# A change to a kernel

A Trainium2 kernel in Tile. Each change is traced through the code before it is run; then its result is given, and at the end why.

## The inputs

From the reference program:

~~~python
D_MODEL = 2048
BATCH = 1
SEQ = 256
DEPTH = 1
MIX_WIDTH = D_MODEL
HEAD_DIM = 128
DSWA_HEADS = (MIX_WIDTH // 2) // HEAD_DIM
DSWA_CONFIGS = ((128, 1), (512, 4), (2048, 16))
ROT_DIM = HEAD_DIM // 4
ROPE_THETA = 500000.0
MLA_HEADS = (MIX_WIDTH // 2) // HEAD_DIM
Q_LORA_RANK = 512
KV_LORA_RANK = 512
QK_NOPE_DIM = 128
QK_ROPE_DIM = 64
V_HEAD_DIM = 128
D_FF = 4 * D_MODEL
Q_BLOCK = 128
NORM_EPS = 1e-6
NEG_INF = -1e30
A_WIDTH = DSWA_HEADS * HEAD_DIM
IN_SPLITS = (A_WIDTH, 2 * A_WIDTH, 3 * A_WIDTH,
             3 * A_WIDTH + Q_LORA_RANK,
             3 * A_WIDTH + Q_LORA_RANK + KV_LORA_RANK)
IN_COLS = 3 * A_WIDTH + Q_LORA_RANK + KV_LORA_RANK + QK_ROPE_DIM
OUT_ROWS = DSWA_HEADS * HEAD_DIM + MLA_HEADS * V_HEAD_DIM
kernel_name = "hybrid_dilated_swa_mla_sandwich"
_drawn_inputs = setup_inputs
def setup_inputs(seed: int = 0) -> dict:
    key = jax.random.key(seed)
    ks = jax.random.split(key, 16)
    f32 = jnp.float32
    def w(k, shape, fan_in):
        return jax.random.normal(k, shape, f32) * (fan_in ** -0.5)
    def gain(k, n):
        return 1.0 + 0.05 * jax.random.normal(k, (DEPTH, n), f32)
    x = jax.random.normal(ks[0], (BATCH, SEQ, D_MODEL), f32)
    offset = jax.random.randint(ks[1], (BATCH, 1), 0, 2048, dtype=jnp.int32)
    positions = offset + jnp.arange(SEQ, dtype=jnp.int32)[None, :]
    return {
        "x": x,
        "positions": positions,
        "norm_attn_pre": gain(ks[2], D_MODEL),
        "norm_attn_post": gain(ks[3], D_MODEL),
        "w_in": w(ks[4], (DEPTH, D_MODEL, IN_COLS), D_MODEL),
        "q_latent_norm": gain(ks[5], Q_LORA_RANK),
        "kv_latent_norm": gain(ks[6], KV_LORA_RANK),
        "w_uq": w(ks[7], (DEPTH, Q_LORA_RANK, MLA_HEADS * (QK_NOPE_DIM + QK_ROPE_DIM)), Q_LORA_RANK),
        "w_ukv": w(ks[8], (DEPTH, KV_LORA_RANK, MLA_HEADS * (QK_NOPE_DIM + V_HEAD_DIM)), KV_LORA_RANK),
        "w_out": w(ks[9], (DEPTH, OUT_ROWS, D_MODEL), OUT_ROWS),
        "norm_mlp_pre": gain(ks[10], D_MODEL),
        "norm_mlp_post": gain(ks[11], D_MODEL),
        "w_up": w(ks[12], (DEPTH, D_MODEL, D_FF), D_MODEL),
        "w_down": w(ks[13], (DEPTH, D_FF, D_MODEL), D_FF),
    }
def setup_inputs(seed=0):
    import zlib
    import numpy as np
    out = dict(_drawn_inputs(seed))
    spreads = {}
    factors = {}
    for name, (base, spread) in spreads.items():
        noise = np.random.default_rng([zlib.crc32(name.encode()), seed]).standard_normal(out[name].shape)
        drawn = base * np.exp(spread * noise) if base else spread * noise
        out[name] = __import__('jax').numpy.asarray(drawn.astype(out[name].dtype))
    for name, factor in factors.items():
        out[name] = (out[name] * factor).astype(out[name].dtype)
    return out
~~~

## The kernel

This version passes the check below. Parts that the changes do not touch are left out, as marked.

~~~python
import numpy as np
import concourse.bass as bass
import concourse.tile as tile
from concourse import mybir
from concourse.masks import make_identity
F32 = mybir.dt.float32
F32R = mybir.dt.float32r
I32 = mybir.dt.int32
BF16 = mybir.dt.bfloat16
AF = mybir.ActivationFunctionType
OP = mybir.AluOpType
PSUM = bass.MemoryType.PSUM
P = 128
D = 2048
S = 256
NB = S // P
KD = D // P
HA = 8
HB = 8
NOPE = 128
RB = 64
RA = 32
QR = 512
KVR = 512
FF = 4 * D
EPS = 1e-6
THETA = 500000.0
CONFIGS = ((128, 1), (512, 4), (2048, 16))
NEG = -1e30
SCALE_A = 128.0 ** -0.5
SCALE_B = float((NOPE + RB)) ** -0.5
CW = 1024
MAGIC = 1.5 * 2.0 ** 23
PI_LO = 3.1415925
# ... lines 35 to 52 left out
RAW_BUFS, W_BUFS, W_AHEAD, AHEAD_NORM = 5, 8, 6, 4
APART = (5, 7)
FINE = 6
X_PIECES = ((2, 1, 1), (3, 2, 2), (5, 4, 3), (8, 7, 3), (11, 10, 3), (14, 13, 3))
N_WARM = 8
B_ORDER = ("k0", "k1", "q0", "k2", "q1", "k3", "q2", "q3")
OUT_PIECES = ((0, 0, 512), (1, 0, 512), (2, 0, 512), (3, 0, 256), (3, 256, 256))
DA = (3.0, 0.5, 3.0, 3.0, 4.0, 3.0, 0.5)
DB = (2.5, 0.5, 2.0, 3.0, 3.0, 2.0)
D_PAIR, D_KR = 3.5, 10.0
D_X0, D_X, D_SS, D_TAB = 8.0, 3.0, 3.0, (14.0, 20.0)
D_NORM, D_HT, D_SECOND = 4.5, 1.5, 4.0
UP_STEP = 2.4
D_BACK, D_TURN, D_NEG, D_LO, D_ADD = 12.0, 8.0, 9.0, 2.0, 26.0
SUMS_AHEAD = 2
UP_PAIRS = [(), *[("ab", "ab2", "ab"), ("ab2", "ab", "ab2")] * 2, ("ab", "ab2", "ab"), ("ab2", "ab", "raw"),
            ("ab", "raw", "raw")]
def up_steps(first, *groups):
    steps = [("k", k) for k in first]
    for i, ks in enumerate(groups):
        steps += [("w", i)] + [("k", k) for k in ks]
    return steps
THREE = up_steps(range(6, 11), (11, 12), (13,), (14, 15))
UP_STEPS = [up_steps(range(16))] + [THREE] * 7
ST = 10 * 256
N_SEVEN = [sum(w == "w" for w, _ in steps) for steps in UP_STEPS]
DOWN_SEVEN = ((7, 9, 11, 13, 15, 19, 21, 23, 27, 29), range(3, 28, 2))
AWAY = range(3, 12, 2)
LATE = 10
SHARED = [k for k in DOWN_SEVEN[0] if k in DOWN_SEVEN[1]]
GT = FF // 512
DOWN_STEPS = [[s for kp in range(2 * GT)
               for s in ([("w", kp)] if kp in ws else [("k", 2 * kp), ("k", 2 * kp + 1)])] for ws in DOWN_SEVEN]
MM = 512 / 2400 + 0.0025
TR = 0.109
class Flow:
    def __init__(self):
        self.clock = 0.0
        self.chains = []
    def start(self, gen, delay=0.0):
        c = [self.clock + delay, gen]
        self.chains.append(c)
        return c
    def spend(self, us):
        self.clock += us
    def pump(self):
        while self.chains:
            c = min(self.chains, key=lambda c: c[0])
            if c[0] > self.clock:
                return
            self._step(c)
    def _step(self, c):
        try:
            c[0] = self.clock + next(c[1])
        except StopIteration:
            self.chains.remove(c)
    def until(self, reached):
        while not reached():
            c = min(self.chains, key=lambda c: c[0])
            self.clock = max(self.clock, c[0])
            self._step(c)
    def finish(self, *chains):
        self.until(lambda: not any(c in self.chains for c in chains))
class Weights:
    def __init__(self, nc, pool, split, bufs, ahead):
        self.nc, self.pool, self.split_fn = nc, pool, split
        self.bufs, self.limit, self.ahead = bufs, bufs, ahead
        self.specs, self.tiles, self.done = [], [], []
        self.first, self.after = {}, {}
    def plan(self, *spec):
        self.specs.append(spec)
        self.done.append(False)
        return len(self.specs) - 1
    def load(self, src, w, name):
        raw = self.pool.tile([P, CW], F32, tag="raw", bufs=RAW_BUFS, name=name)
        out = raw[:, :w]
        if len(src.shape) == 3:
            out = out.rearrange("p (k n) -> p k n", k=src.shape[1])
        self.nc.sync.dma_start(out=out, in_=src)
        return raw
    def emit(self, upto):
        upto = min(upto, self.done.index(False) + self.limit, len(self.specs))
        while len(self.tiles) < upto:
            i = len(self.tiles)
            spec = self.specs[i]
            make = len(spec) == 1
            for f in self.first.pop(i, ()):
                f()
            if not make:
                src, nk, n, g = (*spec, None)[:4]
                w = nk * n
                raw = self.load(src if len(src.shape) == 3 else src.rearrange("(k p) n -> p k n", p=P), w, f"raw{i}")
                for f in self.after.pop(i, ()):
                    f()
            hi = self.pool.tile([P, CW], F32R, tag="hi", bufs=self.bufs, name=f"hi{i}")
            lo = self.pool.tile([P, CW], F32R, tag="lo", bufs=self.bufs, name=f"lo{i}")
            if make:
                spec[0](hi, lo)
                self.tiles.append((hi, lo))
                continue
            def v(t):
                return t[:, :w].rearrange("p (k n) -> p k n", k=nk)
            cuts = [(o, min(o + 512, w)) for o in range(0, w, 512)] if i < FINE else [(0, w)]
            for o, e in cuts:
                self.split_fn(hi[:, o:e], lo[:, o:e], raw[:, o:e], g)
            self.tiles.append((v(hi), v(lo)))
    def get(self, i):
        self.emit(i + 1 + self.ahead)
        return self.tiles[i]
    def free(self, i):
        self.done[i] = True
class Chunk:
    def __init__(self, weights, src, c0, n, kpts, cuts=None, plan=True):
        self.n, self.cuts = n, cuts or [(0, n)]
        self.weights, self.src, self.c0, self.kpts = weights, src, c0, kpts
        self.tiles = []
        self.nk = sum(kpts)
        if plan:
            self.plan(len(kpts))
    def plan(self, n):
        for kp in self.kpts[len(self.tiles):len(self.tiles) + n]:
            k = sum(self.kpts[:len(self.tiles)])
            src = self.src[k * P:(k + kp) * P, self.c0:self.c0 + self.n]
            self.tiles.append((self.weights.plan(src, kp, self.n), k, kp))
class TwoChunk(Chunk):
    def __init__(self, weights, src, c0s):
        self.n, self.cuts, self.nk, self.tiles = 1024, [(0, 512), (512, 512)], KD, []
        two = src[:, c0s[0]:c0s[0] + 2048].rearrange("r (c n) -> r c n", c=2)[:, :, :512]
        for k in range(KD):
            rows = two[k * P:(k + 1) * P]
            if k == 0:
                self.split = [weights.plan(rows[:, c, :], 1, 512) for c in range(2)]
                self.tiles.append((self.split, k, 1))
            else:
                self.tiles.append((weights.plan(rows, 1, 1024), k, 1))
def layer(nc, tc, io):
    flow = Flow()
    def pool(name, side, **kw):
        return tc.alloc_tile_pool(name=name, bufs=1, side=side, **kw)
    con = pool("con", "left")
    spare_con = con.tile([P, 32], F32, name="spare_con")
    wp = pool("wp", "left")
    ps = tc.alloc_tile_pool(name="ps", bufs=1, space=PSUM)
    dram = tc.alloc_tile_pool(name="dram", bufs=1, space=bass.MemoryType.DRAM)
    turn = {}
    def bank(i, name):
        return ps.tile([P, 512], F32, tag=f"bank{i}", bufs=1, name=name)
    def next_bank(first, n, name):
        k = turn[first] = turn.get(first, -1) + 1
        return bank(first + k % n, name)
    def acc_bank(name):
        return next_bank(0, 4, name)
    def tp_bank(name):
        return next_bank(4, 2, name)
    def at_bank(name):
        return next_bank(6, 2, name)
    def mm(out, a, b, start, stop, cost=MM):
        nc.tensor.matmul(out, a, b, start=start, stop=stop)
        flow.spend(cost)
    def transpose(out, a):
        nc.tensor.transpose(out, a, ident)
        flow.spend(TR)
    def split(hi, lo, src, g=None):
        if g is not None:
            return split_gain(hi, lo, src, g)
        nc.scalar.activation(hi, src, AF.Copy)
        nc.vector.tensor_tensor(out=lo, in0=src, in1=hi.bitcast(F32), op=OP.subtract)
    def split_gain(hi, lo, src, g):
        nc.scalar.activation(hi, src, AF.Copy, scale=g)
        nc.vector.scalar_tensor_tensor(
            out=lo, in0=src, scalar=g, in1=hi.bitcast(F32), op0=OP.mult, op1=OP.subtract)
    def tok(t, k, b):
        return t[:, k, b * P:(b + 1) * P]
    weights = Weights(nc, wp, split, W_BUFS, W_AHEAD)
    gcol = con.tile([P, 8 + KD], F32, name="gcol")
    w_in, K2 = io["w_in"], [2] * (KD // 2)
    ch_a = {}
    for half in range(2):
        if not half:
            ch_a[0, "qk"] = TwoChunk(weights, w_in, (0, 1024))
        for i, nm in enumerate("qkv"):
            if half or nm == "v":
                ch_a[half, nm] = Chunk(weights, w_in, i * 1024 + half * 512, 512, K2)
    ch_ckv = Chunk(weights, w_in, 3 * 1024 + QR, KVR + RB, [1] * KD, [(0, 288), (288, 288)])
    ch_cq = Chunk(weights, w_in, 3 * 1024, QR, K2)
    ch_b = []
    for what in B_ORDER:
        pr = int(what[1])
        if what[0] == "k":
            ch_b.append((what, Chunk(weights, io["w_ukv"], pr * 512, 512, [2, 2])))
        else:
            ch_b.append((what, Chunk(weights, io["w_uq"], pr * 384, 384, [2, 2])))
    ch_o = [Chunk(weights, io["w_out"], n * 512, 512, K2, plan=False) for n in range(4)]
    for n, m in ((0, 6), (1, 6), (0, 2), (1, 2), (2, 8), (3, 8)):
        ch_o[n].plan(m)
    def up_weight(j, k):
        return io["w_up"][k * P:(k + 1) * P, j * CW:(j + 1) * CW]
    late = {}
    def seven(load, targets):
        st, tt, H = {}, nc.vector.tensor_tensor, 512
        def fetch():
            ab = st["ab"] = load()
            st["a"], st["b"] = [ab[:, :CW], ab[:, CW:]] if not isinstance(ab, list) else ab
        def sums():
            ab, a, b = st["ab"], st["a"], st["b"]
            t, u = st["t"], st["u"] = targets()
            if not isinstance(ab, list):
                two = [x.rearrange("p (k n) -> p k n", n=H) for x in (t, ab)]
                tt(out=two[0], in0=two[1][:, 0:2, :], in1=two[1][:, 1:4:2, :], op=OP.add)
            else:
                for x, o in ((a, 0), (b, H)):
                    tt(out=t[:, o:o + H], in0=a[:, o:o + H], in1=x[:, H:], op=OP.add)
            tt(out=u[:, :H], in0=t[:, :H], in1=b[:, H:], op=OP.add)
            tt(out=u[:, H:], in0=u[:, :H], in1=b[:, :H], op=OP.add)
        def b11(hi, lo):
            split(hi[:, :H], lo[:, :H], st["a"][:, :H])
        return (fetch, sums), [b11] + [lambda hi, lo, n=n: split(hi, lo, st[n]) for n in "but"]
    def load_two(raw, queue, src):
        queue.dma_start(out=raw.rearrange("p (k n) -> p k n", k=2), in_=src.rearrange("(k p) n -> p k n", p=P))
        return raw
    def seven_up(j, kp):
        def load():
            if UP_PAIRS[j][kp] == "raw":
                return [weights.load(up_weight(j, 2 * kp + i), CW, f"raw_w{j}_{kp}{i}") for i in range(2)]
            return load_two(late[UP_PAIRS[j][kp]], nc.gpsimd if (j, kp) > (1, 0) else nc.sync,
                            io["w_up"][2 * kp * P:(2 * kp + 2) * P, j * CW:(j + 1) * CW])
        return seven(load, lambda: [late["up"].tile([P, CW], F32, tag="T", bufs=2, name=f"{n}{j}_{kp}") for n in "tu"])
    def down_sums(c, kp):
        q = late["st"][:, 2 * CW:2 * CW + 512]
        k = 2 * (kp % 2)
        four_sums(q, uT[kp // 2][:, k:k + 2, :].rearrange("p k s -> p (k s)"))
        left[c, kp] = q
    def down_parts(c, kp):
        st = dpl["dp"].tile([P, CW], F32R, tag="s", bufs=2, name=f"s{c}_{kp}")
        return st, [[st[:, w * 512 + i * P:w * 512 + (i + 1) * P] for w in range(2)] for i in range(4)]
    def down_split(c, kp):
        q = left[c, kp]
        st, left[c, kp] = down_parts(c, kp)
        split(st[:, :512], st[:, 512:], q)
        skeep[kp] = st
    def down_back(c, kp):
        st, left[c, kp] = down_parts(c, kp)
        nc.gpsimd.dma_start(out=st.bitcast(F32), in_=skeep[kp])
    def plan_seven(fetch_sums, fs, after, more=(), late_sums=0, last=()):
        at = max(len(weights.specs) - SUMS_AHEAD, after)
        fetch, sums = fetch_sums
        for n, f in (*more, (0, fetch), (-late_sums, sums), *((0, f) for f in last)):
            weights.first.setdefault(at - n, []).append(f)
        return [weights.plan(f) for f in fs], len(weights.specs)
    wide_u, after = [], 0
    for j in range(FF // CW):
        wide_u.append([])
        for what, k in UP_STEPS[j]:
            if what == "k":
                ts = [weights.plan(up_weight(j, k), 1, CW, *([gcol[:, 8 + k:9 + k]] if j < 2 or k >= 2 * max(N_SEVEN) else []))]
            else:
                ts, after = plan_seven(*seven_up(j, k), after, (), SUMS_AHEAD + 1 if not k and N_SEVEN[j - 1] else 0)
            wide_u[j].append((what, k, ts))
    def down_weight(c, k):
        return io["w_down"][k * P:(k + 1) * P, c * CW:(c + 1) * CW]
    def seven_down(c, kp):
        def load():
            n = DOWN_SEVEN[c].index(kp)
            raw = dpl["ab"]
            if n % 2:
                raw = late["u01" if c else "c"]
            return load_two(raw, nc.gpsimd if c or n > 1 else nc.sync, io["w_down"][2 * kp * P:(2 * kp + 2) * P, c * CW:(c + 1) * CW])
        return seven(load, lambda: [late["st"][:, i * CW:(i + 1) * CW] for i in range(2)])
    dpl, left, skeep, wide_d = {}, {}, {}, []
    for c in range(2):
        wide_d.append([])
        for what, k in DOWN_STEPS[c]:
            if what == "k":
                ts = [weights.plan(down_weight(c, k), 1, CW)]
            else:
                q, parts_q, back = [lambda c=c, k=k, f=f: f(c, k) for f in (down_sums, down_split, down_back)]
                more = {"last": (back,)} if c and k in SHARED else {"more": ((2, q), (1, parts_q))}
                ts, after = plan_seven(*seven_down(c, k), after, **more)
            wide_d[c].append((what, k, ts))
    def in_order(n, apart=(0, 0)):
        f, l = apart[0], n - apart[1]
        return ([(t, b) for b in range(NB) for t in range(f)] + [(t, b) for t in range(f, l) for b in range(NB)]
                + [(t, b) for b in range(NB) for t in range(l, n)])
    def proj(aT, chs, name, order=None, need=None, bank_of=None):
        accs = [[[(bank_of or acc_bank)(f"acc_{name}_{c}_{b}_{i}") for i in range(len(ch.cuts))] for b in range(NB)]
                for c, ch in enumerate(chs)]
        order = order or [(0, t, b) for t, b in in_order(len(chs[0].tiles))]
        left = {(c, b): len(ch.tiles) for c, ch in enumerate(chs) for b in range(NB)}
        uses = {}
        for c, t, b in order:
            ch = chs[c]
            i, k0, kp = ch.tiles[t]
            ws = [weights.get(x) for x in (i if isinstance(i, list) else [i])]
            i = i if isinstance(i, list) else [i]
            if need:
                need(k0 + kp - 1, b)
            if i[0] < FINE:
                hl = [(0, 0), (1, 0)], [(0, 1)]
            else:
                hl = [(0, 0), (0, 1), (1, 0)],
            for g, passes in enumerate(hl):
                for kk in range(kp):
                    k = k0 + kk
                    for j, (o, m) in enumerate(ch.cuts):
                        wt, o = (ws[j], 0) if len(ws) > 1 else (ws[0], o)
                        for p, (x, w) in enumerate(passes):
                            mm(accs[c][b][j][:, :m], tok(aT[x], k, b), wt[w][:, kk, o:o + m],
                               k == 0 and g == 0 and p == 0,
                               k == ch.nk - 1 and g == len(hl) - 1 and p == len(passes) - 1, MM * m / 512)
                    flow.pump()
            left[c, b] -= 1
            for x in i:
                uses[x] = uses.get(x, 0) + 1
                if uses[x] == NB:
                    weights.free(x)
            if not left[c, b]:
                yield c, b, accs[c][b]
    def rstd_of(ss, n, width, name, by=None):
        t = con.tile([P, n], F32, tag="rs_t", bufs=2, name=f"t_{name}")
        r = con.tile([P, n], F32, name=f"rstd_{name}")
        s, e = by or (1.0 / width, EPS)
        nc.vector.tensor_scalar(t, ss, s, e, op0=OP.mult, op1=OP.add)
        nc.gpsimd.tensor_tensor(out=r, in0=t, in1=neg_half.to_broadcast([P, n]), op=OP.pow)
        return r
    mix = pool("mix", "right")
    pa = pool("pa", "right")
    mixT = [mix.tile([P, HA + HB, S], F32R, name=f"mixT_{w}") for w in ("hi", "lo")]
    mix.tile([P, 64], F32, name="mix_pad")
    xT = [pa.tile([P, KD, S], F32R, name=f"xT_{w}") for w in ("hi", "lo")]
    pa.tile([P, 104], F32, name="pa_pad")
    neg_half = con.tile([P, 1], F32, name="neg_half")
    nc.gpsimd.memset(neg_half, -0.5)
    ident = con.tile([P, P], F32, name="ident")
    make_identity(nc, ident)
    warm = con.tile([P, 1], F32, name="warm")
    if N_WARM:
        zero = mix.tile([P, 512], BF16, name="zero")
        nc.vector.memset(zero, 0.0)
        wb = tp_bank("warm")
        for _ in range(N_WARM):
            nc.tensor.matmul(wb, zero[:, :P], zero, start=True, stop=True)
    def x_load(k0, nk):
        raw = wp.tile([P, CW], F32, tag="raw", bufs=RAW_BUFS, name=f"xraw{k0}")
        v = raw[:, :nk * (S + 1)].rearrange("p (k s) -> p k s", k=nk)
        nc.sync.dma_start(out=v, in_=io["xt"][k0 * P:(k0 + nk) * P, :].rearrange("(k p) s -> p k s", p=P))
        return v
    def x_piece(k0, nk):
        v = x_load(k0, nk)
        for kk in range(nk):
            k = k0 + kk
            split_gain(xT[0][:, k, :], xT[1][:, k, :], v[:, kk, :S], v[:, kk, S:S + 1])
    for i, k0, nk in X_PIECES:
        weights.first[i] = [lambda k0=k0, nk=nk: x_piece(k0, nk)]
    nc.scalar.activation(warm, neg_half, AF.Copy)
    x0 = x_load(0, 1)[:, 0]
    def x_first():
        nc.vector.tensor_scalar_mul(xT[0][:, 0, :], x0[:, :S], x0[:, S:])
        nc.vector.scalar_tensor_tensor(out=xT[1][:, 0, :], in0=x0[:, :S], scalar=x0[:, S:],
                                       in1=xT[0][:, 0, :].bitcast(F32), op0=OP.mult, op1=OP.subtract)
    weights.after[0] = [x_first]
    weights.emit(2)
    xs = [mix.tile([P, D], F32, name=f"x{b}") for b in range(NB)]
    cst = mix.tile([P, 704], F32, name="cst")
    freq, bias_a, bias_b = cst[:, 0:192], cst[:, 192:448], cst[:, 448:704]
    pos_i = con.tile([P, NB], I32, name="pos_i")
    trig = mix.tile([P, 2, NB, 96], F32, name="trig")
    ss0 = con.tile([P, NB], F32, name="ss0")
    ss0h = con.tile([P, NB, 2], F32, name="ss0h")
    rstd0 = []
    def prelude():
        yield D_X0
        nc.scalar.dma_start(out=gcol, in_=io["gains"])
        for pc in range(4):
            for b in range(NB):
                c = slice(pc * 512, (pc + 1) * 512)
                nc.sync.dma_start(out=xs[b][:, c], in_=io["x"][b * P:(b + 1) * P, c])
                yield D_X
        yield D_SS
        for b in range(NB):
            for pc in range(2):
                c = slice(pc * 1024, (pc + 1) * 1024)
                junk = pa.tile([P, 1024], BF16, tag="v", name=f"junk0_{b}{pc}")
                nc.scalar.activation(junk, xs[b][:, c], AF.Square, accum_out=ss0h[:, b, pc:pc + 1])
                yield 1.5
        nc.vector.reduce_sum(ss0, ss0h, axis=mybir.AxisListType.X)
        rstd0.append(rstd_of(ss0, NB, D, "pre"))
    def tables():
        yield D_TAB[0]
        nc.scalar.dma_start(out=pos_i, in_=io["pos"])
        nc.scalar.dma_start(out=cst, in_=io["consts"])
        yield D_TAB[1]
        pos_f = con.tile([P, NB], F32, name="pos_f")
        nc.vector.tensor_copy(pos_f, pos_i)
        ang = pa.tile([P, 2, NB, 96], F32, tag="qkT", bufs=2, name="ang")
        kk_ = pa.tile([P, 2, NB, 96], F32, tag="qkT", bufs=2, name="kk_")
        for w in range(2):
            for b in range(NB):
                nc.vector.tensor_scalar_mul(ang[:, w, b, :], freq[:, w * 96:(w + 1) * 96], pos_f[:, b:b + 1])
            nc.vector.tensor_scalar(kk_[:, w], ang[:, w], 1.0 / (2 * np.pi), 0.25 * w, op0=OP.mult, op1=OP.add)
        yield 1.0
        nc.vector.tensor_scalar(kk_, kk_, MAGIC, -MAGIC, op0=OP.add, op1=OP.add)
        for c in (C1, C2, C3):
            nc.vector.scalar_tensor_tensor(out=ang, in0=kk_, scalar=-c, in1=ang, op0=OP.mult, op1=OP.add)
        yield 1.0
        nc.vector.tensor_scalar_add(ang[:, 1], ang[:, 1], float(np.pi / 2))
        nc.vector.tensor_scalar(ang, ang, PI_LO, -PI_LO, op0=OP.min, op1=OP.max)
        yield 4.0
        nc.scalar.activation(trig, ang, AF.Sin)
    def rope(tmp_pool, dst, src, half, nh, first, name):
        w = 2 * half
        def table(i, lo, hi):
            return trig[:, i, :, first + lo:first + hi].unsqueeze(2).to_broadcast([P, NB, nh, hi - lo])
        t1 = tmp_pool.tile([P, NB, nh, w], F32, tag="rp1", bufs=1, name=f"rp1_{name}")
        t2 = tmp_pool.tile([P, NB, nh, w], F32, tag="rp2", bufs=1, name=f"rp2_{name}")
        nc.vector.tensor_tensor(out=t1, in0=src, in1=table(1, 0, w), op=OP.mult)
        nc.vector.tensor_tensor(out=t2[:, :, :, :half], in0=src[:, :, :, half:], in1=table(0, 0, half), op=OP.mult)
        nc.vector.tensor_tensor(out=t2[:, :, :, half:], in0=src[:, :, :, :half], in1=table(0, half, w), op=OP.mult)
        nc.vector.tensor_tensor(out=dst, in0=t1, in1=t2, op=OP.add)
    def softmax_pv(wk, dl, sc, bias, scale, v, head, name):
        s = wk.tile([P, 384], F32, tag="s", bufs=2, name=f"s_{name}")
        st = wk.tile([P, 8], F32, tag="st", bufs=3, name=f"st_{name}")
        spans = ((0, 128, bias[:, 128:256]), (128, 384, bias))
        for i, (a, e, m) in enumerate(spans):
            nc.vector.tensor_tensor_reduce(
                out=s[:, a:e], in0=sc[:, a:e], in1=m, op0=OP.add, op1=OP.max, scale=1.0,
                scalar=-3e38, accum_out=st[:, i:i + 1])
        nc.vector.tensor_scalar_mul(st[:, 2:4], st[:, 0:2], -scale)
        yield dl[2]
        for i, (a, e, m) in enumerate(spans):
            nc.scalar.activation(s[:, a:e], s[:, a:e], AF.Exp, bias=st[:, 2 + i:3 + i], scale=scale,
                                 accum_out=st[:, 4 + i:5 + i])
        yield dl[3]
        nc.vector.reciprocal(st[:, 6:8], st[:, 4:6])
        for i, (a, e, m) in enumerate(spans):
            nc.vector.tensor_scalar_mul(s[:, a:e], s[:, a:e], st[:, 6 + i:7 + i])
        yield dl[4]
        tp = tp_bank(f"pT_{name}")
        for c in range(3):
            transpose(tp[:, c * P:(c + 1) * P], s[:, c * P:(c + 1) * P])
        pT = wk.tile([P, 384], F32, tag="pT", bufs=2, name=f"pT_{name}")
        nc.scalar.activation(pT, tp[:, :384], AF.Copy)
        yield dl[5]
        o = at_bank(f"o_{name}")
        mm(o[:, :S], v[0], pT[:, :S], True, False, 2 * MM)
        mm(o[:, P:S], v[1], pT[:, S:384], False, True, MM)
        split(mixT[0][:, head, :], mixT[1][:, head, :], o[:, :S])
    def heads_a(qkv, half, hs, after):
        while any(c in flow.chains for c in after):
            yield 0.5
        for h in hs:
            nm = f"a{half}{h}"
            tp = tp_bank(f"qkT_{nm}")
            for i, w in enumerate("qk"):
                for b in range(NB):
                    transpose(tp[:, (2 * i + b) * P:(2 * i + b + 1) * P], qkv[w][:, b, h * 128:(h + 1) * 128])
            qkT = pa.tile([P, 512], F32, tag="qkT", bufs=2, name=f"qkT_{nm}")
            nc.vector.tensor_copy(qkT, tp)
            yield DA[0]
            sc = at_bank(f"sc_{nm}")
            mm(sc[:, 0:128], qkT[:, 0:128], qkT[:, 256:384], True, True, MM)
            mm(sc[:, 128:384], qkT[:, 128:256], qkT[:, 256:512], True, True, 2 * MM)
            yield DA[1]
            yield from softmax_pv(pa, DA, sc, bias_a, SCALE_A,
                                  [qkv["v"][:, b, h * 128:(h + 1) * 128] for b in range(NB)], half * 4 + h, nm)
            yield DA[6]
    def evac_a(t, accs, nm, half):
        while pre in flow.chains:
            yield 0.5
        for b in range(NB):
            nc.scalar.activation(t[:, b, :], accs[b][0], AF.Copy, scale=rstd0[0][:, b:b + 1])
        yield 1.0
        while tab in flow.chains:
            yield 0.5
        if nm != "v":
            tv = t.rearrange("p b (h d) -> p b h d", d=128)[:, :, :, :RA]
            rope(pa, tv, tv, RA // 2, 4, 0, f"{nm}{half}")
    pre = flow.start(prelude())
    tab = flow.start(tables())
    heads, evacs = [], []
    for half in range(2):
        qkv = {}
        for nms in (("qk", "v") if not half else "qkv"):
            accs = [acc for _, _, acc in proj(xT, [ch_a[half, nms]], f"{nms}{half}",
                                              bank_of=at_bank if (half, nms) == (0, "v") else None)]
            for i, nm in enumerate(nms):
                t = pa.tile([P, NB, 512], F32, tag=nm, name=f"{nm}_{half}")
                qkv[nm] = t
                evacs.append(flow.start(evac_a(t, [[acc[i]] for acc in accs], nm, half)))
            flow.pump()
        flow.finish(*heads)
        heads = [flow.start(heads_a(qkv, half, hs, evacs), 2.0 + d) for hs, d in (((0, 1), 0.0), ((2, 3), D_PAIR))]
    lat = pool("lat", "left")
    ckv = lat.tile([P, NB, KVR + RB], F32, name="ckv")
    cq = lat.tile([P, NB, QR], F32, name="cq")
    ss1 = con.tile([P, 2, NB], F32, name="ss1")
    rstd1 = {}
    latT = {"kv": [t[:, HA + 4:, :] for t in mixT]}
    def latent(c, i, n, pl):
        for b in range(NB):
            junk = pl.tile([P, 512], BF16, tag="junk", bufs=1, name=f"junk_{n}{b}")
            nc.scalar.activation(junk, c[:, b, :512], AF.Square, accum_out=ss1[:, i, b:b + 1])
        rstd1[n] = rstd_of(ss1[:, i, :], NB, 512, n)
        cT = latT[n]
        for k2 in range(2):
            t = tp_bank(f"c{n}t_{k2}")
            for kk in range(2):
                k = 2 * k2 + kk
                for b in range(NB):
                    transpose(t[:, kk * S + b * P:kk * S + (b + 1) * P], c[:, b, k * P:(k + 1) * P])
            for kk in range(2):
                k = 2 * k2 + kk
                g = (4 if n == "kv" else 0) + k
                split_gain(cT[0][:, k, :], cT[1][:, k, :], t[:, kk * S:(kk + 1) * S], gcol[:, g:g + 1])
            yield 1.0
    for _, b, acc in proj(xT, [ch_ckv], "ckv"):
        for i in range(2):
            nc.scalar.activation(ckv[:, b, i * 288:(i + 1) * 288], acc[i][:, :288], AF.Copy, scale=rstd0[0][:, b:b + 1])
    kv_chain = flow.start(latent(ckv, 0, "kv", lat), 2.0)
    for _, b, acc in proj(xT, [ch_cq], "cq"):
        nc.scalar.activation(cq[:, b, :], acc[0], AF.Copy, scale=rstd0[0][:, b:b + 1])
    flow.finish(kv_chain, *heads)
    pa.release()
    pb = pool("pb", "right")
    krT = pb.tile([P, 2, S], F32, name="krT")
    def shared_key():
        kr = pb.tile([P, NB, 2, RB], F32, name="kr")
        for j in range(2):
            rope(pb, kr[:, :, j:j + 1, :], ckv[:, :, 512:576].unsqueeze(2), RB // 2, 1, 32, f"kr{j}")
        nc.gpsimd.memset(krT, 0.0)
        yield 3.0
        t = tp_bank("krt")
        for b in range(NB):
            transpose(t[:, b * P:(b + 1) * P], kr[:, b].rearrange("p a d -> p (a d)"))
        for j in range(2):
            nc.vector.tensor_copy(krT[j * 64:(j + 1) * 64, j, :], t[j * 64:(j + 1) * 64, :S])
    latT["q"] = [pb.tile([P, 4, S], F32R, name=f"cqT_{w}") for w in ("hi", "lo")]
    pb.tile([P, 104], F32, name="pb_pad")
    q_chain = flow.start(latent(cq, 1, "q", pb), 2.0)
    kr_chain = flow.start(shared_key(), D_KR)
    kT = pb.tile([P, HB, S], F32, name="kT")
    vB = pb.tile([P, NB, HB, 128], F32, name="vB")
    def keys(pr, kb):
        t = tp_bank(f"kt{pr}")
        for h in range(2):
            for b in range(NB):
                transpose(t[:, h * S + b * P:h * S + (b + 1) * P], kb[:, b, h, :])
        nc.vector.tensor_copy(kT[:, 2 * pr:2 * pr + 2, :], t.rearrange("p (h s) -> p h s", h=2))
        yield 0
    def pair_b(pr, qb, after):
        qv = qb.rearrange("p b (h d) -> p b h d", d=192)
        qr = pb.tile([P, NB, 2, RB], F32, tag="qr", bufs=1, name=f"qr{pr}")
        rope(pb, qr, qv[:, :, :, 128:192], RB // 2, 2, 32, f"qr{pr}")
        yield 1.0
        t = tp_bank(f"qt{pr}")
        for h in range(2):
            for b in range(NB):
                transpose(t[:, h * S + b * P:h * S + (b + 1) * P], qv[:, b, h, :128])
        qT = pb.tile([P, 2, S], F32, tag="qT", bufs=2, name=f"qT{pr}")
        nc.vector.tensor_copy(qT, t.rearrange("p (h s) -> p h s", h=2))
        yield 1.5
        t = tp_bank(f"qrt{pr}")
        for b in range(NB):
            transpose(t[:, b * P:(b + 1) * P], qr[:, b].rearrange("p a d -> p (a d)"))
        qrT = pb.tile([P, S], F32, tag="qrT", bufs=2, name=f"qrT{pr}")
# ... lines 617 to 621 left out
        def head(j):
            h = 2 * pr + j
            sc = at_bank(f"sc_b{h}")
            for o, b in ((0, 0), (128, 1)):
                n = (b + 1) * P
                qs = slice(b * P, (b + 1) * P)
                mm(sc[:, o:o + n], qT[:, j, qs], kT[:, h, :n], True, False, (b + 1) * MM)
                mm(sc[:, o:o + n], qrT[:, qs], krT[:, j, :n], False, True, (b + 1) * MM)
            yield DB[1]
            yield from softmax_pv(pb, DB, sc, bias_b, SCALE_B, [vB[:, b, h, :] for b in range(NB)], HA + h, f"b{h}")
        second = flow.start(head(1), D_PAIR)
        yield from head(0)
# ... lines 634 to 636 left out
    for what, ch in ch_b:
        pr = int(what[1])
        if what[0] == "k":
            kb = pb.tile([P, NB, 2, 128], F32, tag="kb", bufs=1, name=f"kb{pr}")
            for _, b, acc in proj(latT["kv"], [ch], f"ukv{pr}"):
                av = acc[0].rearrange("p (h w d) -> p h w d", h=2, w=2)
                nc.scalar.activation(kb[:, b], av[:, :, 0, :], AF.Copy, scale=rstd1["kv"][:, b:b + 1])
                nc.scalar.activation(vB[:, b, 2 * pr:2 * pr + 2, :], av[:, :, 1, :], AF.Copy, scale=rstd1["kv"][:, b:b + 1])
            k_chain[pr] = flow.start(keys(pr, kb), 2.0)
        else:
            flow.finish(q_chain)
            qb = pb.tile([P, NB, 384], F32, tag="qb", bufs=2, name=f"qb{pr}")
            for _, b, acc in proj(latT["q"], [ch], f"uq{pr}"):
                nc.scalar.activation(qb[:, b, :], acc[0][:, :384], AF.Copy, scale=rstd1["q"][:, b:b + 1])
            after = [kr_chain, k_chain[pr]] + ([pair_chain[pr - 1]] if pr else [])
            pair_chain[pr] = flow.start(pair_b(pr, qb, after), 2.0)
    ssy = [con.tile([P, 4], F32, name=f"ssy{b}") for b in range(NB)]
    ssx = [con.tile([P, 4], F32, name=f"ssx{b}") for b in range(NB)]
    gg4, gg = con.tile([P, 4], F32, name="gg4"), con.tile([P, 1], F32, name="gg")
    ssr = [con.tile([P, 2], F32, name=f"ssr{b}") for b in range(NB)]
    rstd2 = [None] * NB
    parts = [0] * NB
    def out_evac(n, b, a):
        po, yg, g_post = late["po"], late["yg"], late["g_post"]
        c = slice(n * 512, (n + 1) * 512)
        junk = po.tile([P, 512], BF16, tag="junk", bufs=1, name=f"junko{n}{b}")
        nc.scalar.activation(junk, a, AF.Square, accum_out=ssy[b][:, n:n + 1])
        nc.vector.tensor_tensor(out=yg[b][:, c], in0=a, in1=g_post[:, c], op=OP.mult)
    pw, pwi = [con.tile([P, NB], F32, name=n) for n in ("pw", "pwi")]
    pws = con.tile([P, 4, NB], F32, name="pws")
    pwk, pwn = dram.tile([P, NB], F32, name="pwk"), spare_con[:, :NB]
    xkeep = [dram.tile([P, D], F32, name=f"xkeep{b}") for b in range(NB)]
    def by_quarter(rows):
        return rows.rearrange("(t q) d -> q t d", q=4)
    def powers():
        po, g_post = late["po"], late["g_post"]
        yield 8.0
        for n in range(4):
            junk = po.tile([P, 512], BF16, tag="junk", bufs=1, name=f"junkg{n}")
# ... lines 676 to 683 left out
        nc.vector.tensor_scalar_mul(pwi, pwi, 0.5)
        nc.gpsimd.dma_start(out=pwk, in_=pwi)
        for i, (v, c) in enumerate(((pwi, 1.0 / D), (pwi, EPS), (pw, EPS))):
            nc.vector.scalar_tensor_tensor(out=pws[:, i, :], in0=v, scalar=c, in1=v, op0=OP.mult, op1=OP.mult)
        for q in range(4):
            nc.gpsimd.dma_start(out=pwn[32 * q:32 * q + 32], in_=by_quarter(pwk)[q])
        for b in range(NB):
            for c in (slice(0, CW), slice(CW, D)):
                nc.vector.tensor_scalar_mul(xs[b][:, c], xs[b][:, c], pw[:, b:b + 1])
                yield 1.5
    def residual(b):
# ... lines 695 to 697 left out
        def update(ns):
            cs = [slice(n * 512, (n + 1) * 512) for n in ns]
            for c in cs:
                nc.vector.scalar_tensor_tensor(out=xs[b][:, c], in0=yg[b][:, c], scalar=r, in1=xs[b][:, c],
                                               op0=OP.mult, op1=OP.add)
        update((0, 1))
        yield D_NORM
        for n in range(4):
            t = tp_bank(f"ht{n}{b}")
            for k in range(4):
                transpose(t[:, k * P:(k + 1) * P], xs[b][:, n * 512 + k * P:n * 512 + (k + 1) * P])
            tv = t.rearrange("p (k s) -> p k s", k=4)
            if n in (0, 1):
                update((n + 2,))
            split(hT[0][:, 4 * n:4 * n + 4, b * P:(b + 1) * P], hT[1][:, 4 * n:4 * n + 4, b * P:(b + 1) * P], tv)
            parts[b] += 1
            yield D_HT
        nc.sync.dma_start(out=xkeep[b], in_=xs[b])
        for n in range(4):
            c = slice(n * 512, (n + 1) * 512)
            junk = po.tile([P, 512], BF16, tag="junk", bufs=1, name=f"junkx{n}{b}")
# ... lines 719 to 724 left out
    def heads_done(k, b):
        if k >= HA:
            flow.finish(pair_chain[(k - HA) // 2])
    def h_done(k, b):
        flow.until(lambda: 4 * parts[b] > k)
    res = [None] * NB
    for ns in ((0, 1), (2,), (3,)):
        if len(ns) == 2:
            order = [(c, t, b) for ts in (range(6), range(6, 8)) for c in range(2) for t in ts for b in range(NB)]
        else:
            order = [(0, t, b) for t, b in in_order(8, (0, APART[0] if ns == (3,) else 0))]
        for c, b, acc in proj(mixT, [ch_o[n] for n in ns], f"o{ns[0]}", order, heads_done):
            n = ns[c]
            if not late:
# ... lines 739 to 742 left out
                late["hT"] = [hp.tile([P, KD, S], F32R, name=f"hT_{w}") for w in ("hi", "lo")]
                po = late["po"] = pool("po", "right")
                late["g_post"] = po.tile([P, D], F32, name="g_post")
                nc.sync.dma_start(out=late["g_post"],
                                  in_=io["norm_attn_post"].partition_broadcast(P).rearrange("p o d -> p (o d)"))
                late["yg"] = [po.tile([P, D], F32, name=f"yg{b}") for b in range(NB)]
# ... lines 749 to 757 left out
    def u_tile(j):
        if j not in uT:
            if j in (0, 1, 10, 11, 12, 13):
                t2 = late["u01" if j < 2 else "ab2" if j < 12 else "ab"][:, j % 2 * CW:(j % 2 + 1) * CW]
            else:
                tag = {"tag": "T", "bufs": 2} if j > 13 else {"tag": f"uT{j}", "bufs": 1}
                t2 = late["up"].tile([P, CW], F32, name=f"uT{j}", **tag)
            uT[j] = t2.rearrange("p (k s) -> p k s", k=4)
        return uT[j]
    def up_evac(j, b, acc, order):
        yield UP_STEP * order
        if j < GT - 2:
            r = late["up"].tile([P, 512], F32, tag="r", bufs=3, name=f"r{j}_{b}")
        else:
            r = u_tile(j)[:, 2 * b:2 * b + 2, :].rearrange("p k s -> p (k s)")
        nc.scalar.activation(r, acc, AF.Relu, scale=rstd2[b])
        nc.scalar.activation(r, r, AF.Square)
        keep = dram.tile([P, 512], F32, name=f"rkeep{j}_{b}")
        nc.scalar.dma_start(out=keep.rearrange("(a t) (q c) -> (t q) a c", a=4, q=4),
                            in_=r.rearrange("m (a c) -> m a c", a=4))
        flow.start(turn_u(j, b, keep), D_BACK + (8.0 if (j, b) == (GT - 1, NB - 1) else 0.0))
    turned = set()
    def turn_u(j, b, keep):
# ... lines 781 to 783 left out
        else:
            x = late["up"].tile([P, 512], F32, tag="r", bufs=3, name=f"x{j}_{b}")
        nc.scalar.dma_start(out=x, in_=keep)
        yield D_TURN
        nc.vector.transpose(u_tile(j)[:, :, b * P:(b + 1) * P].rearrange("p k (q t) -> p k q t", q=4),
# ... lines 789 to 793 left out
    def lo_away(g):
        ukeep[g] = dram.tile([P, CW], F32, name=f"ukeep{g}")
        u = uT[g].rearrange("p k s -> p (k s)")
        for h in range(2):
            c = slice(h * 512, (h + 1) * 512)
            t = late["up"].tile([P, 512], F32, tag="r", bufs=3, name=f"neg{g}_{h}")
            nc.scalar.activation(t.bitcast(F32R), u[:, c], AF.Copy, scale=-1.0)
            yield 1.0
            nc.scalar.dma_start(out=ukeep[g][:, c], in_=t)
# ... lines 803 to 809 left out
        for h in range(2):
            c = slice(h * 512, (h + 1) * 512)
            nc.gpsimd.dma_start(out=ukeep[g][:, c], in_=u[:, c], accum_op=OP.add)
            yield 2.0 if g < LATE else 10.0
    def split_u(c, g):
        flow.until(lambda: g in turned)
        if (c, g) == (0, 0):
            uh, ul = [wp.tile([P, CW], F32R, tag=w, bufs=W_BUFS, name=f"u{w}0").rearrange("p (k s) -> p k s", k=4)
                      for w in ("hi", "lo")]
        else:
            uh = dpl["dp"].tile([P, 4, S], F32R, tag="uhi", bufs=2, name=f"uhi{c}_{g}")
            ul = u_lo.pop((c, g), None) or lo_tile(c, g)
        u, h, l = [x.rearrange("p k s -> p (k s)") for x in (uT[g], uh, ul)]
        if c and g or g in AWAY:
            nc.scalar.activation(h, u, AF.Copy)
            if not c:
                load_lo(c, g, ul)
# ... lines 827 to 830 left out
    def lo_tile(c, g):
        if c and g > 3 and g % 4 in (0, 3):
            return late["up"].tile([P, 4, S], F32R, tag="uT4" if g % 4 else "uT2", bufs=1, name=f"ulo{c}_{g}")
        return dpl["dp"].tile([P, 4, S], F32R, tag="ulo", bufs=2, name=f"ulo{c}_{g}")
    def load_lo(c, g, ul=None):
        if ul is None:
            ul = u_lo[c, g] = lo_tile(c, g)
        nc.gpsimd.dma_start(out=ul.rearrange("p k s -> p (k s)").bitcast(F32), in_=ukeep[g])
    def keep_u(g):
        ukeep[g] = dram.tile([P, CW], F32, name=f"ukeep{g}")
        nc.sync.dma_start(out=ukeep[g], in_=us[0, g][1].rearrange("p k s -> p (k s)").bitcast(F32))
    def keep_s(kp):
        st, skeep[kp] = skeep[kp], dram.tile([P, CW], F32, name=f"skeep{kp}")
        nc.sync.dma_start(out=skeep[kp], in_=st.bitcast(F32))
    def four_sums(q, f):
        tt = nc.vector.tensor_tensor
        fs, qs = [x.rearrange("p (k s) -> p k s", s=P) for x in (f, q)]
        tt(out=qs[:, 0:2], in0=fs[:, 0:2], in1=fs[:, 1:4:2], op=OP.subtract)
        tt(out=qs[:, 2], in0=qs[:, 0], in1=fs[:, 3], op=OP.add)
        tt(out=qs[:, 3], in0=fs[:, 2], in1=qs[:, 2], op=OP.subtract)
    sums = []
    def left_sums(kp):
# ... lines 853 to 858 left out
        fs, qs = [x.rearrange("p (k s) -> p k s", s=P) for x in (f, q)]
        keep = kp >= min(N_SEVEN[1:])
        n = 512 if keep else 384
        tt(out=qs[:, 0], in0=fs[:, 0], in1=fs[:, 1], op=OP.subtract)
        tt(out=qs[:, 3] if keep else fs[:, 1], in0=fs[:, 1], in1=fs[:, 3], op=OP.subtract)
        tt(out=qs[:, 1], in0=qs[:, 0], in1=fs[:, 3], op=OP.add)
        tt(out=qs[:, 2], in0=fs[:, 2], in1=qs[:, 1], op=OP.subtract)
        st = [late["st"][:, 768 * kp + i * n:768 * kp + (i + 1) * n] for i in range(2)]
        yield 3.0
        for t, x in ((hs, f), (st, q[:, :n])):
            nc.scalar.activation(t[0], x, AF.Copy)
        yield 1.5
        for t, x in ((hs, f), (st, q[:, :n])):
            tt(out=t[1], in0=x, in1=t[0].bitcast(F32), op=OP.subtract)
        s3, s2, s4, *s1 = [[t[:, i * P:(i + 1) * P] for t in st] for i in range(n // P)]
        sums.append((s3, s1[0] if keep else [t[:, P:S] for t in hs], s2, s4))
        yield 0.5
    def all_sums():
        for kp in range(2):
            yield from left_sums(kp)
        yield 8.0
        yield from left_sums(2)
    def three(out, a, w, first, last):
        for i, (x, y) in enumerate(((0, 0), (0, 1), (1, 0))):
            mm(out, a[x], w[y], first and i == 0, last and i == 2)
    def seven_products(ts, left, accs, m, first, last, m_first=False):
        (a11, a12, a22), (s3, s1, s2, s4) = left
        prods = ((a11, 0, 0, 1), (a12, 1, 0, (0, 0)), (s4, 1, 1, (0, 1)), (s2, 2, 0, 6), (a22, 2, 1, (1, 0)),
# ... lines 887 to 889 left out
        for p, (a, i, half, to) in enumerate(prods):
# ... lines 891 to 897 left out
    def close(c, m):
        tt = nc.vector.tensor_tensor
        nc.scalar.activation(c[0], m[1], AF.Copy)
        for out, x, y, op in ((1, m[6], c[0], OP.subtract), (2, m[7], c[1], OP.subtract),
                              (3, m[5], c[2], OP.subtract), (1, m[5], c[1], OP.add)):
            tt(out=c[out], in0=x, in1=y, op=op)
        return dict(zip(PARTS, c))
    def closing():
        return [late["c"][:, i * 512:(i + 1) * 512] for i in range(4)]
    PARTS = ((0, 0), (0, 1), (1, 0), (1, 1))
    evac = []
    for j in range(FF // CW):
        at = {bn: 4 * (j % 2) + i for i, bn in enumerate(PARTS)}
# ... lines 911 to 918 left out
        for t, b in order:
            what, k, tiles = steps[t]
            if (j, t, b) == (0, 8, 0):
# ... lines 922 to 925 left out
                late["st"] = late["up"].tile([P, ST], F32R, tag="st", bufs=1, name="st")
                for n in ("ab", "ab2", "c", "u01"):
                    late[n] = late["up"].tile([P, 2 * CW], F32, name=n)
# ... lines 929 to 968 left out
    ssd = [con.tile([P, 4], F32, name=f"ssd{b}") for b in range(NB)]
    def down_mm(c, u, k, b, n, w, first, last):
        three(y[b][2 * c + n], [tok(u[x], k % 4, b) for x in range(2)], [t[:, 0, n * 512:n * 512 + 512] for t in w],
              first, last)
    def spare(i, n):
        return uT[i + n // 2].rearrange("p k s -> p (k s)")[:, (n % 2) * 512:(n % 2) * 512 + 512]
    def square(n, b, of=None):
        junk = dpl["dp"].tile([P, 512], BF16, tag="junk", bufs=1, name=f"junkd{n}{b}")
        nc.scalar.activation(junk, y[b][n] if of is None else of, AF.Square, accum_out=ssd[b][:, n:n + 1])
    def gain(n, b):
        yg[n, b] = spare(2 * b, n)
        nc.vector.tensor_tensor(out=yg[n, b], in0=y[b][n], in1=spare(4, n), op=OP.mult)
    def final(b):
        part = con.tile([P, 2], F32, name=f"part{b}")
# ... lines 983 to 985 left out
        t = con.tile([P, 1], F32, tag="rs_f", bufs=2, name=f"t_fin{b}")
        r = con.tile([P, 1], F32, name=f"rstd_fin{b}")
# ... lines 988 to 1011 left out
    def load_gain(n, out):
        nc.sync.dma_start(out=out, in_=io["norm_mlp_post"][:, n * 512:(n + 1) * 512]
                          .partition_broadcast(P).rearrange("p o d -> p (o d)"))
    def half_evac(more, g_half):
        order = [(b, n) for n in range(2) for b in range(NB)]
        for b, n in order:
            yg[n, b] = more[b, n]
            nc.vector.tensor_tensor(out=yg[n, b], in0=y[b][n], in1=yg[n, b], op=OP.add)
        added[0] = True
        yield 20.0
        for b, n in order:
            square(n, b, yg[n, b])
            yield 4.0
            nc.vector.tensor_tensor(out=yg[n, b], in0=yg[n, b], in1=g_half[n], op=OP.mult)
            yield 1.0
    added = [False]
    def three_more(out, a, w):
        for x, z in ((0, 0), (0, 1), (1, 0)):
            nc.tensor.matmul(out, a[x], w[z], start=False, stop=(x, z) == (1, 0), skip_group_check=True)
            flow.spend(MM)
    hp.release()
    dp = dpl["dp"] = pool("dp", "left")
    late["st"] = up.tile([P, ST], F32, tag="st", bufs=1, name="st_down")
    dpl["ab"] = dp.tile([P, 2 * CW], F32, name="ab_down")
    us, loaded = {(0, 0): u_next}, [0]
    for c in range(2):
        for i, (b, n) in enumerate(PARTS):
            y[b][2 * c + n] = bank(4 * c + i, f"y{b}{2 * c + n}")
        accs = {(b, n): y[b][2 * c + n] for b, n in PARTS}
        ws = DOWN_SEVEN[c]
        for t, (what, k, tiles) in enumerate(wide_d[c]):
# ... lines 1043 to 1075 left out
            if (c, what, k) == (0, "k", 36):
                g_half = [late["up"].tile([P, 512], F32, tag="r", bufs=3, name=f"g_half{n}") for n in range(2)]
# ... lines 1078 to 1130 left out
def build(nc, arrays):
    io = {n: nc.dram_tensor(f"in_{n}", a.shape, mybir.dt.from_np(a.dtype), kind="ExternalInput").ap()
          for n, a in arrays.items()}
    io["out"] = nc.dram_tensor("out_0", (S, D), F32, kind="ExternalOutput").ap()
    with tile.TileContext(nc) as tc, tc.manual_schedule():
        layer(nc, tc, io)
def kernel(**inputs):
    import concourse.bacc as bacc
    from concourse.bass_utils import run_bass_kernel_spmd
    nc = bacc.Bacc("TRN2", target_bir_lowering=False, num_devices=1)
    arrays = arrays_of({n: np.asarray(v) for n, v in inputs.items()})
    build(nc, arrays)
    r = run_bass_kernel_spmd(nc, [{f"in_{n}": a for n, a in arrays.items()}], core_ids=[0])
    return r.results[0]["out_0"].reshape(1, S, D)
~~~

## The check

Each version is built for the chip and then run in the instruction-level simulator with its race detector on. The run must end, and the outputs must be finite and agree with the reference within bounds. A version can fail by a data race, a semaphore race, a deadlock, NaN or inf, wrong values, a read of memory that it has not written, or a refusal by the build. The simulator fills memory that was never written with NaN and refuses most reads of bytes that still belong to an earlier tile. Tile gives a tile its slot at its first write; tiles of one tag take their slots in the order in which the code first writes them, while other ready work may be reordered; a deadlock over slots is found when the kernel is built.

## Change 1, to the kernel above

~~~diff
--- before.py
+++ after.py
@@ -443,8 +443,8 @@
         yield D_TAB[1]
         pos_f = con.tile([P, NB], F32, name="pos_f")
         nc.vector.tensor_copy(pos_f, pos_i)
-        ang = pa.tile([P, 2, NB, 96], F32, tag="qkT", bufs=2, name="ang")
-        kk_ = pa.tile([P, 2, NB, 96], F32, tag="qkT", bufs=2, name="kk_")
+        ang = pa.tile([P, 2, NB, 96], F32, tag="q", name="ang")
+        kk_ = pa.tile([P, 2, NB, 96], F32, tag="k", name="kk_")
         for w in range(2):
             for b in range(NB):
                 nc.vector.tensor_scalar_mul(ang[:, w, b, :], freq[:, w * 96:(w + 1) * 96], pos_f[:, b:b + 1])
@@ -501,16 +501,10 @@
             yield 0.5
         for h in hs:
             nm = f"a{half}{h}"
-            tp = tp_bank(f"qkT_{nm}")
-            for i, w in enumerate("qk"):
-                for b in range(NB):
-                    transpose(tp[:, (2 * i + b) * P:(2 * i + b + 1) * P], qkv[w][:, b, h * 128:(h + 1) * 128])
-            qkT = pa.tile([P, 512], F32, tag="qkT", bufs=2, name=f"qkT_{nm}")
-            nc.vector.tensor_copy(qkT, tp)
-            yield DA[0]
+            qT, kT = [qkv[w][:, :2, h * P:(h + 1) * P] for w in "qk"]
             sc = at_bank(f"sc_{nm}")
-            mm(sc[:, 0:128], qkT[:, 0:128], qkT[:, 256:384], True, True, MM)
-            mm(sc[:, 128:384], qkT[:, 128:256], qkT[:, 256:512], True, True, 2 * MM)
+            mm(sc[:, 0:128], qT[:, 0], kT[:, 0], True, True, MM)
+            mm(sc[:, 128:384], qT[:, 1], kT, True, True, 2 * MM)
             yield DA[1]
             yield from softmax_pv(pa, DA, sc, bias_a, SCALE_A,
                                   [qkv["v"][:, b, h * 128:(h + 1) * 128] for b in range(NB)], half * 4 + h, nm)
@@ -519,13 +513,30 @@
         while pre in flow.chains:
             yield 0.5
         for b in range(NB):
-            nc.scalar.activation(t[:, b, :], accs[b][0], AF.Copy, scale=rstd0[0][:, b:b + 1])
+            out, a = t[:, b + (nm != "v"), :], accs[b][0]
+            if nm != "v":
+                out, a = [v.rearrange(f"p ({o}) -> p a h c", a=4, h=4) for v, o in ((out, "a h c"), (a, "h a c"))]
+            nc.scalar.activation(out, a, AF.Copy, scale=rstd0[0][:, b:b + 1])
         yield 1.0
         while tab in flow.chains:
             yield 0.5
-        if nm != "v":
-            tv = t.rearrange("p b (h d) -> p b h d", d=128)[:, :, :, :RA]
-            rope(pa, tv, tv, RA // 2, 4, 0, f"{nm}{half}")
+        if nm == "v":
+            return
+        tv = t[:, 1:, :128].rearrange("p b (h d) -> p b h d", d=RA)
+        rope(pa, tv, tv, RA // 2, 4, 0, f"{nm}{half}")
+        keeps = [dram.tile([P, 512], F32, name=f"keep{nm}{half}{b}") for b in range(NB)]
+        yield 2.0
+        for b in range(NB):
+            nc.gpsimd.dma_start(out=keeps[b].rearrange("(a t) (q c) -> (t q) a c", a=4, q=4),
+                                in_=t[:, b + 1, :].rearrange("m (a c) -> m a c", a=4))
+        yield 5.0
+        for b in range(NB):
+            nc.gpsimd.dma_start(out=t[:, b + 1, :], in_=keeps[b])
+        yield 8.0
+        for b in range(NB):
+            nc.vector.transpose(t[:, b, :].rearrange("p (h t q) -> p h q t", h=4, q=4),
+                                t[:, b + 1, :].rearrange("p (q h c) -> p h q c", q=4, h=4))
+            yield 1.0
     pre = flow.start(prelude())
     tab = flow.start(tables())
     heads, evacs = [], []
@@ -535,7 +546,7 @@
             accs = [acc for _, _, acc in proj(xT, [ch_a[half, nms]], f"{nms}{half}",
                                               bank_of=at_bank if (half, nms) == (0, "v") else None)]
             for i, nm in enumerate(nms):
-                t = pa.tile([P, NB, 512], F32, tag=nm, name=f"{nm}_{half}")
+                t = pa.tile([P, NB + (nm != "v"), 512], F32, tag=nm, name=f"{nm}_{half}")
                 qkv[nm] = t
                 evacs.append(flow.start(evac_a(t, [[acc[i]] for acc in accs], nm, half)))
             flow.pump()
~~~

### Trace

1. Hunks in diff order.
- `tables`: `ang` and `kk_` move from tag `qkT` to tags `q` and `k` (one slot each).
- `heads_a`: removes four transposes, the `qkT` tile, its DVE copy and `yield DA[0]`. The score matmuls now read tiles `q` and `k` directly.
- `evac_a`: writes slots 1 and 2 of a `[P, 3, 512]` tile in (a h c) order. It ropes the first 128 columns, stores to DRAM `keeps`, loads back and block-transposes into slots 0 and 1.
- The q and k tiles grow to three rows. `v` keeps two.

2. Is the layout right? The evacuation puts head h, dimension 32a+c, at column 128a+32h+c. RA is 32, so `t[:, 1:, :128]` holds exactly the rope dimensions of four heads, shape [P,2,4,32]. The DRAM store gives keep[32a+t, 128q+32h+c] = token 4t+q. The block transpose sends this to partition 32a+c, column 128h+4t+q, which is dimension by token. Heads take `[:, :2, h*P:(h+1)*P]`, so q0, q1, k0, k1 are right. Values close.

3. Does a transpose destroy its neighbour's input? b=0 reads slot 1 and writes slot 0. b=1 reads slot 2 and writes slot 1, which b=0 has already read. Tile tracks these accesses and supplies the waits, and also orders store, load and transpose through `keeps`. The VectorE transpose works in 32x32 blocks in SBUF. Its patterns have three free dimensions, and the output step is 4 fp32 elements; the Trainium skill does not forbid that step. The 256-column `kT` operand for `sc[:, 128:384]` fits one bank.

4. Space: q and k grow by 2048 bytes each, and the two 2048-byte `qkT` slots go. Net growth is zero.

5. Tags q and k in half 0: `ang` and `kk_` have their last readers in `tables`, and `evac_a` polls `while tab in flow.chains` only after its first write. When is that write? The qk projection has 32 visits of 6 MM (1.295 us), ending at clock 41.44. `tables` ends near 43.4. `prelude` issues its eight x loads at 9.07, 12.52, 15.54, 19.43, 23.31, 27.20, 31.08 and 34.97, resumes at 38.85, then does its squares at 42.09, 44.03, 45.97 and 47.92, and ends at 49.86. `evac_a` waits on `pre`, so q_0 is first written at 49.86, after the last read of `ang` is emitted. That closes.

6. Tag q in half 1: are all reads of q_0 emitted before q_1 is written, and if not, does that matter? The new `evac_a` runs: copy at 49.86, rope 51.15, store 53.74, load 58.92, transposes 67.34 and 68.63, end 69.93. The v projection ended at 62.16, so q1's projection is already running, with pump points 0.6475 apart. Both head chains poll `after` and are released together at 69.93.

7. From 69.93, 20 of q1's 32 groups (12.95 us) remain.
- Chain A issues sc of head 0 and chain B sc of head 2; the clock becomes 71.23.
- Max at 71.23 (A and B).
- Exp at 74.46 for both.
- Scaling at 77.70 for both.
- P transposes plus `pT` copies at 82.24 and 82.57; the clock becomes 82.89.
- A's PV is due at 85.23 and B's at 85.56.
- q1's projection has three groups left and ends at 84.84. Its `evac_a` is pumped at once. `pre` and `tab` are gone, so the ScalarE copies into q_1 are emitted there.

The PV steps of heads 0 and 2 and the score matmuls of heads 1 and 3 are all emitted afterwards. `flow.finish(*heads)` stands only after the whole q, k, v loop, so it does not help.

8. What does each queue wait for? q_1 shares q_0's single slot, so its ScalarE write waits for every q_0 reader, including the matmuls `sc_a01` and `sc_a03`. `at_bank` alternates two banks: sc head 0 bank 6, sc head 2 bank 7, o head 0 bank 6, o head 2 bank 7, sc head 1 bank 6. Thus `sc_a01` must wait until `split(mixT[0]..., o[:, :S])` has read bank 6. That split begins with `nc.scalar.activation(hi, src, AF.Copy)`, emitted at about 85.5, behind the q_1 copy on ScalarE. The Trainium skill's PSUM page calls the ScalarE queue strict FIFO. So the q_1 copy waits for `sc_a01`, `sc_a01` waits for the o split, and the o split stands behind the q_1 copy: a cycle.

9. Is the same cycle in the version before? There the heads began at 64.75 and 67.78, and the same clock gives q1's projection ending near 88.52. Both PV steps and their splits (83.11 and 85.49) were emitted already, and head 1's transposes at 83.76. Head 3's transposes came at 86.14, also before that end. They read q_0 into a `tp_bank`, whose previous `pT` copy was emitted earlier on ScalarE, so these reads of q_0 closed no loop. The removed transposes and `qkT` copy were what separated q_0's readers from the `at_bank` turn.

10. Could the estimate slip? The o splits must precede 84.84, and A's is due at 85.23 and B's at 85.56. `sc_a03` also needs bank 7's o split. The schedule is manual, and these clocks are deterministic, so emission order is fixed by the printed delays. Reordering ready work by the builder could only matter if it moved the split past the q_1 copy.

11. Remaining places: k_1 has the same slot rule but comes a projection later. `v` reads are unchanged. `keeps` names are unique per nm, half and b. No write-before-read gap appears: slots 1 and 2 are written whole, and slot 0 is written by the transpose before the heads leave their poll.

12. Weighing: layout, space and dependencies of the new DRAM turn close. The one fault found is the slot cycle among q_0/q_1, bank 6 and the ScalarE queue, caused by the longer evacuation and by scores reading q_0 directly. The forecast is a deadlock, most likely found at build time. The residual doubt is the hand-run clock.

Verdict before the run: it deadlocks (chance of passing: 24 in 100).

### Result

The version deadlocked.

~~~text
DeadlockException: Deadlock detected!
Tile raw44_1060 (needed by I-1061, InstDMACopy from kernel.py::131) is waiting for a slot of tag 'raw' of pool 'wp' (bufs=5); all of that tag's slots are held by raw39_910, raw40_964, raw41_986, raw42_1012, raw43_1030.
Tile q_1_905 (needed by I-906, InstActivation from kernel.py::519) is waiting for a slot of tag 'q' of pool 'pa' (bufs=1); all of that tag's slots are held by q_0_524.
Tile sc_a01_937 (needed by I-938, InstMatmult from kernel.py::210) is waiting for a slot of tag 'bank6' of pool 'ps' (bufs=1); all of that tag's slots are held by o_a00_919.
If the tiles on a line above must be live at the same time, raise bufs= for their tag or give some of them another tag.
  line 1153, in kernel: build(nc, arrays)
  line 1146, in build: with tile.TileContext(nc) as tc, tc.manual_schedule():
~~~

## Trying a fix

Step 8 found it: `q_1_905` waits for tag `q`, held by `q_0_524`; a remaining reader, `sc_a01_937`, waits for `bank6` behind `o_a00_919`, whose split follows q_1's copy on ScalarE. Raw44 is downstream. Half-1 evacuations must follow the half-0 heads; polling leaves projections running.

~~~diff
--- before.py
+++ after.py
@@ -510,6 +510,6 @@
                                   [qkv["v"][:, b, h * 128:(h + 1) * 128] for b in range(NB)], half * 4 + h, nm)
             yield DA[6]
-    def evac_a(t, accs, nm, half):
-        while pre in flow.chains:
+    def evac_a(t, accs, nm, half, before):
+        while any(c in flow.chains for c in (pre, *before)):
             yield 0.5
         for b in range(NB):
@@ -549,5 +549,5 @@
                 t = pa.tile([P, NB + (nm != "v"), 512], F32, tag=nm, name=f"{nm}_{half}")
                 qkv[nm] = t
-                evacs.append(flow.start(evac_a(t, [[acc[i]] for acc in accs], nm, half)))
+                evacs.append(flow.start(evac_a(t, [[acc[i]] for acc in accs], nm, half, tuple(heads))))
             flow.pump()
         flow.finish(*heads)
~~~

Every half-0 score and PV is emitted before q_1, k_1 or v_1 is written, so the cycle goes without more space. The tuple keeps half-1 heads out of the poll. The new risk is v1 reusing q1's accumulator banks before q_1's copy: heads should end near 105 and k1 near 110 on the flow clock, leaving about five units. A hidden value or race fault in the DRAM turn remains possible. Chance of passing: 83 in 100.

The patched version passed the check.

The run confirms that the half-0 evacuations, the DRAM turn and the poll build and give right values; it was not run on a chip. The patch cures the fault for the check and adds order: "must follow the half-0 heads" is too strong, since q_1's copy need only be emitted after the ScalarE copies on which the remaining readers of q_0 depend, among them the o splits of heads 0 and 2. It gives up overlap of q_1's evacuation with the heads' later steps; by the flow clock the heads end before k1's projection does, so k_1's evacuation is not held. Moreover, v1's bank order still rests on the delays.

## Why change 1 failed

The deciding rule: a one-slot tag is freed only after its tile's last access, here a read, and ScalarE executes in order. So, where `manual_schedule` fixes the order, no reader of the old tile may depend on a ScalarE copy emitted after the new tile's first write, which is here a ScalarE copy itself. The one-slot tags stand in the code, the in-order queue on a skill page. Before the change, transposes into a `tp_bank` read the old tile, and by the trace's clock the first heads' splits came earlier.

On a chip. The build stops while the instructions are being ordered, so no program exists and nothing reaches a chip.

The trace in hindsight. The forecast was right, and by the true cause. Steps 7 and 8 decided it; the message confirms both held slots, and its ids show the q_1 copy emitted before `o_a00`.

Step 5's clocks hold. Below FINE a visit also pumps after four MM, so both chains first run at 0.86; `prelude` is then due at 8.86 and 12.07 and resumes at 9.07 and 12.52. `tables` resumes at 15.54, 36.26, 37.56, 38.85 and 43.38, which is the step's "near 43.4". `prelude` ends at 49.86, and the step's conclusion stands.

Recounting gives 69.93, 84.84, 85.23 and 85.56 to within 0.02, and 88.52 for the earlier kernel. The result settles step 12's doubt about the hand-run clock.

To carry over. When a staging copy is removed so that matmuls read a one-slot tile directly, list that tile's last readers. Check that none depends, as here through a PSUM bank, on work that is emitted after the next tile's first write on the in-order engine that makes that write.
